# A change to a kernel

A Trainium2 kernel in raw Bass. Each change is traced through the code before it is run; then its result is given, and at the end why.

## The inputs

From the reference program:

~~~python
D_MODEL = 1024
BATCH = 1
SEQ = 256
DEPTH = 1
CHUNK = 64
EPS = 1e-6
N_BRANCH = 2
CONV_DIM = D_MODEL
CONV_WIDTH = 3
SSM_EXPAND = 2
D_SSM = SSM_EXPAND * D_MODEL
SSM_HEAD_DIM = 64
SSM_HEADS = D_SSM // SSM_HEAD_DIM
SSM_GROUPS = 8
SSM_STATE = 128
SSM_CONV_WIDTH = 4
SSM_CONV_DIM = D_SSM + 2 * SSM_GROUPS * SSM_STATE
DT_MIN = 1e-3
DT_MAX = 1e-1
D_FF = 4 * D_MODEL
N_MOD = 6
HEAD_DIM = 64
FOX_HEADS = 8
DIFF_HEADS = 4
FOX_WIDTH = FOX_HEADS * HEAD_DIM
DIFF_WIDTH = DIFF_HEADS * 2 * HEAD_DIM
MIX_WIDTH = FOX_WIDTH + DIFF_WIDTH
IN_WIDTH = 3 * FOX_WIDTH + FOX_HEADS + 3 * DIFF_WIDTH
D_FF_2 = ((8 * D_MODEL // 3 + 255) // 256) * 256
BLOCK_Q = 128
_drawn_inputs = setup_inputs
def setup_inputs(seed=0):
    out = dict(first_inputs(seed))
    for name, value in second_inputs(seed + 1).items():
        if name != "x":
            out[name + "_2"] = value
    return out
def setup_inputs(seed=0):
    import zlib
    import numpy as np
    out = dict(_drawn_inputs(seed))
    spreads = {}
    factors = {'ssm_conv_b': 8.0,
     'd_skip': 7.037,
     'ssm_norm_w': 3.275,
     'ln1_g_2': 8.0,
     'ln2_g_2': 8.0,
     'b_f_2': 8.0,
     'fox_qk_g_2': 8.0,
     'diff_qk_g_2': 8.0,
     'diff_lam_2': 3.197,
     'diff_norm_g_2': 26.428}
    for name, (base, spread) in spreads.items():
        noise = np.random.default_rng([zlib.crc32(name.encode()), seed]).standard_normal(out[name].shape)
        drawn = base * np.exp(spread * noise) if base else spread * noise
        out[name] = __import__('jax').numpy.asarray(drawn.astype(out[name].dtype))
    for name, factor in factors.items():
        out[name] = (out[name] * factor).astype(out[name].dtype)
    return out
~~~

## The kernel

This version passes the check below. Parts that the changes do not touch are left out, as marked.

~~~python
from contextlib import ExitStack
import numpy as np
import concourse.bass as bass
from concourse import mybir
F32 = mybir.dt.float32
F32R = mybir.dt.float32r
I32 = mybir.dt.int32
ALU = mybir.AluOpType
ACT = mybir.ActivationFunctionType
AX_X = mybir.AxisListType.X
P = 128
T = 256
TT = T // P
D = 1024
KB = D // P
CW = 256
NB = CW // P
DSSM = 2 * D
HEADS = 32
GROUPS = 8
HD = 64
DFF1 = 4 * D
DFF2 = 2816
EPS = 1e-6
NEG = -1.0e30
LAM_INIT = 0.2
NRAW, NHL, NACC, NF = 3, 3, 3, 4
NA0 = 2 * D // CW
U1, YC, YS, MG, U2, HID, U3, MX, U4, HID2 = 0, 8, 16, 32, 40, 48, 80, 88, 96, 104
class Step:
    def __init__(self, kind, j, part, kts, cols, act, kt0=0, k=0, nk=1):
        self.kind, self.j, self.part, self.kts, self.cols = kind, j, part, kts, cols
        self.act, self.kt0, self.k, self.nk = act, kt0, k, nk
        self.tokens_out = kind in ("dt", "fv", "dv", "fg")
        self.last = k == nk - 1
        self.g = None
        self.full = kts * cols == KB * CW
        self.tile = None
def plan():
    steps = []
    def add(kind, j, w, r0, rows, c0, cols, act, kt0=0, k=0, nk=1):
        steps.append(Step(kind, j, (w, r0, rows, c0, cols), rows // P, cols, act, kt0, k, nk))
    w_in = "w_in"
    GL, CB, CC, CX, Z, XBC = 0, 2 * D, 3 * D, 4 * D, 5 * D, 5 * D + DSSM
    DT = XBC + DSSM + 2 * GROUPS * P
# ... lines 46 to 94 left out
def tile_rows(w, part, kts):
    name, r0, rows, c0, cols = part
    return w[name][0][r0:r0 + rows, c0:c0 + cols].reshape(kts, P, cols).transpose(1, 0, 2).reshape(P, kts * cols)
N_VEC = 3 * HEADS + 8 + 4 * HD
# ... lines 99 to 120 left out
def build(nc, a, out):
    steps = plan()
    NS = len(steps)
    first = {}
    for n, s in enumerate(steps):
        first.setdefault((s.kind, s.j, s.k), n)
    start_of = {}
    for n, s in enumerate(steps):
        start_of.setdefault(s.kind, n)
    QK_ORDER = [(s.kind, s.j) for s in steps if s.kind in ("dq", "dk", "fq", "fk")]
    X0, C0, Z0, I0 = (start_of[k] for k in ("xbc", "cc", "z", "dq"))
    SCAN0 = C0 + 1
    NCOL = 12 * KB - NB * NA0
    XCOL = 2 * KB
    ACOL = NCOL - KB
    col_step = [1 + m if m < XCOL else SCAN0 + 17 + m - XCOL if m < ACOL else start_of["o2"] + 2 + m - ACOL
                for m in range(NCOL)]
    col_at = {n: m for m, n in enumerate(col_step)}
    MOD1_AT, MOD2_AT, MOD3_AT, MOD4_AT = (col_step[c - NB * NA0 - 1] + 3 for c in (48, 64, 88, 96))
    tick_at = {(I0 + slot // NB, slot % NB): m
               for m, slot in enumerate((6, 7, 9, 10, 14, 15, 16, 18, 20, 21, 22, 23, 24, 25))}
    LO_NB = 1
    last_ticks = range(len(tick_at), 21)
    stream = [("ada", n) for n in range(NA0)] + [("step", 0), ("step", 1)]
    for n in range(2, NS):
        stream.append(("step", n))
        if n - 4 in col_at:
            stream.append(("col", col_at[n - 4]))
    raw_stream = [item for item in stream if item[0] != "col"]
    raw_at = {item: r for r, item in enumerate(raw_stream)}
    with ExitStack() as ctx, ExitStack() as programs:
        def sb(name, shape, dt=F32, stack=ctx):
            return stack.enter_context(nc.sbuf_tensor(name, shape, dt))
        sems = {}
        class Sems:
            def __call__(self, name):
                if name not in sems:
                    sems[name] = ctx.enter_context(nc.semaphore(name))
                return sems[name]
        S = Sems()
# ... lines 161 to 181 left out
        stg = sb("stg", [P, 2, T + 3])
        cv = sb("cv", [P, 2, T])
        cct = sb("cct", [P, 2, T])
        gt = sb("gt", [P, 2, T])
# ... lines 186 to 189 left out
        DIAG = [diag_a[:, 0, :], diag_a[:, 1, :], diag_b[:, 0, :], diag_b[:, 1, :]]
# ... lines 191 to 200 left out
        EX = [ex[:, 0, :], ex[:, 1, :]] + [t_[:, :, :].rearrange("p a b -> p (a b)")[:, 0:3 * P] for t_ in (gt, cct)]
# ... lines 202 to 237 left out
        acc = [ctx.enter_context(nc.psum_tensor(f"acc{i}", [P, 512], F32)) for i in range(NACC)]
        M0, M1, M2, M3, M4 = (ctx.enter_context(nc.psum_tensor(f"m{i}", [P, 512], F32)) for i in range(5))
# ... lines 240 to 242 left out
        ssm_w = par[:, 2, :]
        SH = [mod[:, 0:8], mod[:, 24:32], None, mod[:, 48:56], mod[:, 72:80]]
        SCL = [mod[:, 8:16], mod[:, 32:40], None, mod[:, 56:64], mod[:, 80:88]]
        GATE = [mod[:, 16:24], mod[:, 40:48], mod[:, 64:72], mod[:, 88:96]]
        LN = [ln_cols[:, 0:8], ln_cols[:, 8:16], None, ln2_cols[:, 0:8], ln2_cols[:, 8:16]]
        NORM_U = [U1, U2, None, U3, U4]
        NEG_LAM = small[:, 0:1]
        def dest(i):
            for base, hi, lo, n0 in ((HID2, hidh, hidl, 0), (U4, uh, ul, 0), (MX, mxh, mxl, None), (U3, uh, ul, 0),
                                     (HID, hidh, hidl, 0), (U2, uh, ul, 0), (MG, ych, ycl, 0), (YS, ysh, ysl, 0),
                                     (YC, ych, ycl, 0), (U1, uh, ul, 0)):
                if i >= base:
                    b = i - base
                    if n0 is None:
                        b = (b + 4) % 8
                    return hi[:, b, :], lo[:, b, :]
        def operands(base):
            return {U1: (uh, ul), YC: (ych, ycl), YS: (ysh, ysl), MG: (ych, ycl), U2: (uh, ul), HID: (hidh, hidl),
                    U3: (uh, ul), MX: (mxh, mxl), U4: (uh, ul), HID2: (hidh, hidl)}[base]
        def raw_of(item, s=None):
            slot = raw_at[item] % NRAW
            return raw[:, slot, 0:s.kts, 0:s.cols] if s else raw[:, slot, :, :]
        def ada_of(n):
            return raw_of(("ada", n)).rearrange("p k c -> p (k c)").rearrange("p (b k) -> p b k", k=D)
        def wait_raw(eng, item):
            r = raw_at[item]
            eng.wait_ge(S(f"raw_in{r % NRAW}"), 16 * (r // NRAW + 1))
        N_CONST = 20
        def drained(s, nb):
            i = NB * s.j + nb
            if s.kind in ("dq", "dk", "fq", "fk"):
                return "qk_raw", NB * QK_ORDER.index((s.kind, s.j)) + nb + 1
            return {
                "dt": ("dt_z", nb + 1), "fg": ("fg_z", nb + 1), "xbc": ("cv_init", i + 1), "cc": ("cc_out", i + 1),
                "cx": ("cx_in", i + 1), "cb": ("f_ready", YC + i + 1), "gc": ("gate", i + 1), "gs": ("gate", 9 + i),
                "co": ("gate_used", i + 1), "so": ("gate_used", 9 + i), "z": ("sz_done", i + 1),
                "wo": ("x_ready", i + 1), "dn": ("x_ready", KB + i + 1), "o2": ("x_ready", 3 * KB + i + 1),
                "d2": ("x_ready", 4 * KB + i + 1), "up": ("relu", i + 1), "gt": ("silu_g", i + 1),
                "u2": ("f_ready", HID2 + i + 1), "dv": ("v_out", i + 1), "fv": ("v_out", 5 + i),
            }[s.kind]
        def product_with(w):
            return w // 2 if w < 8 else w - 4
        def product_of(w):
            return product_with(w) if 0 <= w < 16 and (w >= 8 or w % 2) else None
        def split_late(n):
            return I0 <= n < start_of["o2"]
        def z_blocks(zs):
            return range(NB * (zs - 5), NB * (zs - 4)) if 5 <= zs < 9 else range(8, 16) if zs == 9 else ()
        unfinished = [0]
        for s_ in steps:
            unfinished.append(unfinished[-1] + (not s_.last))
        def wait_step(eng, n):
            if steps[n].last:
                eng.wait_ge(S("acc_ready"), steps[n].g + NB)
            else:
                eng.wait_ge(S("part_done"), unfinished[n + 1])
        block = programs.enter_context(nc.Block())
        @block.sync
        def _(sp):
            sp.dma_start(cact[:, 0, :], a["c_rows"][0:1, :].to_broadcast([P, D])).then_inc(S("c_in"), 16)
            sp.dma_start(par_all[:, :], a["params"]).then_inc(S("par_in"), 16)
            for item in stream:
                kind, n = item
                if kind == "col":
                    if n == 0:
                        sp.wait_ge(S("pc"), N_CONST)
                    elif n == XCOL:
                        sp.wait_ge(S("y_done"), HEADS)
                    elif n == ACOL:
                        sp.wait_ge(S("pv_done"), 12)
                    if n >= 2:
                        sp.wait_ge(S("col_sum"), n - 1)
                    sp.dma_start(colw[:, n % 2, :], a["ada_cols"][n]).then_inc(S(f"col_in{n % 2}"), 16)
                    continue
                r = raw_at[item]
                if r >= NRAW:
                    before, b = raw_stream[r - NRAW]
                    if before == "step":
                        sp.wait_ge(S("lo_ready"), b + 1)
                    else:
                        sp.wait_ge(S("ada_sum"), b + 1)
                if kind == "step":
# ... lines 325 to 335 left out
            for b in range(KB):
                sp.wait_ge(S("x_ready"), 4 * KB + b + 1)
                sp.dma_start(out[:, b * T:(b + 1) * T], xT[:, b, :]).then_inc(S("out_done"), 16)
            sp.wait_ge(S("out_done"), 16 * KB)
        @block.gpsimd
        def _(pool):
            pool.memset(ident[:, :], 0.0).then_inc(S("pc"), 1)
            pool.memset(ones[:, :], 1.0).then_inc(S("pc"), 1)
            pool.memset(blk64[:, :], 0.0).then_inc(S("pc"), 1)
            pool.memset(tri[:, :], 1.0).then_inc(S("pc"), 1)
            pool.memset(min_st[:, :], 0.0).then_inc(S("pc"), 1)
            pool.memset(mask_ts[:, :], 0.0).then_inc(S("pc"), 1)
            pool.memset(eps[:, :], EPS).then_inc(S("pc"), 1)
            pool.memset(stg[:, :, 0:3], 0.0).then_inc(S("pc"), 1)
            distf = ex[:, 0, :]
            disti = ex[:, 1, :].bitcast(I32)
            pool.iota(disti[:, 0:P], pattern=[[1, P]], base=0, channel_multiplier=-1).then_inc(S("pc"), 1)
            pool.iota(disti[:, P:3 * P], pattern=[[1, T]], base=-P, channel_multiplier=-1).then_inc(S("pc"), 1)
            pool.wait_ge(S("pc"), 10)
            pool.affine_select(out=ident[:, :], in_=ident[:, :], compare_op=ALU.not_equal, fill=1.0, base=0,
                               pattern=[[-1, P]], channel_multiplier=1).then_inc(S("pc"), 1)
            for i, o in enumerate((0, HD)):
                pool.wait_ge(S("pc"), 11 + i)
                pool.memset(blk64[o:o + HD, o:o + HD], 1.0).then_inc(S("pc"), 1)
            pool.wait_ge(S("pc"), 13)
            pool.affine_select(out=tri[:, :], in_=tri[:, :], compare_op=ALU.is_ge, fill=0.0, base=0,
                               pattern=[[1, T]], channel_multiplier=-1).then_inc(S("pc"), 1)
            pool.affine_select(out=min_st[:, :], in_=min_st[:, :], compare_op=ALU.is_ge, fill=NEG, base=0,
                               pattern=[[1, T]], channel_multiplier=-1).then_inc(S("pc"), 1)
            pool.tensor_copy(distf, disti).then_inc(S("pc"), 1)
            pool.wait_ge(S("pc"), 16)
            for dst, src in ((mask_ts, mask_ts[:, :]), (dist_ts, distf)):
                pool.affine_select(out=dst[:, 0:P], in_=src[:, 0:P], compare_op=ALU.is_ge, fill=NEG, base=0,
                                   pattern=[[-1, P]], channel_multiplier=1).then_inc(S("pc"), 1)
                pool.affine_select(out=dst[:, P:3 * P], in_=src[:, P:3 * P], compare_op=ALU.is_ge, fill=NEG, base=P,
                                   pattern=[[-1, T]], channel_multiplier=1).then_inc(S("pc"), 1)
            def lo_part(i):
                hi, lo = dest(i)
                pool.wait_ge(S("act_hi"), i + 1)
                pool.tensor_tensor(lo, fr[:, i % NF, :], hi.bitcast(F32), ALU.subtract).then_inc(S("act_lo"), 1)
# ... lines 376 to 393 left out
            for n in range(NS):
# ... lines 395 to 407 left out
                if 0 <= zs < 8:
                    for nb in range(NB):
                        b = NB * zs + nb
                        pool.wait_ge(S("sz_done"), b + 1)
                        pool.wait_ge(S("yadd_done"), b + 1)
                        pool.tensor_tensor(xs[:, b, :], xs[:, b, :], gt[:, nb, :], ALU.mult).then_inc(S("yz_done"), 1)
                for b in z_blocks(zs):
                    lo_part(YS + b)
# ... lines 416 to 437 left out
        def _(act):
            def split_hi(n):
                s = steps[n]
                wait_raw(act, ("step", n))
                if n >= NHL:
                    wait_step(act, n - NHL)
                act.activation(w_hi[:, n % NHL, 0:s.kts, 0:s.cols], raw_of(("step", n), s), ACT.Copy)\
                   .then_inc(S("hi_ready"), 1)
            def hi_part(i, shift=None):
                hi, _ = dest(i)
                x = fr[:, i % NF, :]
                act.wait_ge(S("f_ready"), i + 1)
                if shift is None:
                    act.activation(hi, x, ACT.Copy).then_inc(S("act_hi"), 1)
                else:
                    act.activation(hi, x, ACT.Identity, bias=shift)
                    act.activation(x, x, ACT.Identity, bias=shift).then_inc(S("act_hi"), 1)
            def x_square(i):
                if i < KB:
                    act.wait_ge(S("x_in"), 16)
                else:
                    act.wait_ge(S("x_ready"), i + 1 - KB)
                if i >= 4:
                    act.wait_ge(S("xsum_done"), i - 3)
                act.activation(sq[:, i % 4, :], xT[:, i % KB, :], ACT.Square).then_inc(S("xsq"), 1)
            def log_exp_table():
                act.preload_act_table_set("natural_log_exp_and_others")
            def inverse_root(dst, sums, n, done):
                link(act.activation(dst, sums, ACT.Ln, bias=eps[:, :], scale=1.0 / n))
                act.activation(dst, dst, ACT.Exp, scale=-0.5).then_inc(S(done), 1)
            def x_root(n):
                log_exp_table()
                act.wait_ge(S("xsum_done"), KB * (n + 1))
                inverse_root(rt[:, 0, :], M4[:, 0:T], D, "xroot")
            def x_norm(n):
                if n:
                    x_root(n)
                if NORM_U[n] is not None:
                    for b in range(KB):
                        hi_part(NORM_U[n] + b, SH[n][:, b:b + 1] if b % 2 == 0 else None)
            chain = [0]
            def link(ins):
                chain[0] += 1
                ins.then_inc(S("act_chain"), 1)
                act.wait_ge(S("act_chain"), chain[0])
            def log1p_exp_parts(w, z, k):
                act.wait_ge(S(("dt_z", "fg_z")[k]), NB)
                link(act.activation(w[:, 0, :], z, ACT.Abs))
                act.activation(w[:, 1, :], w[:, 0, :], ACT.Exp, scale=-1.0).then_inc(S("sp_e"), 1)
                act.wait_ge(S("sp_w"), k + 1)
                act.activation(w[:, 3, :], w[:, 2, :], ACT.Ln).then_inc(S("sp_ln"), 1)
            act.wait_ge(S("pc"), N_CONST)
            act.wait_ge(S("par_in"), 16)
            act.wait_ge(S("c_in"), 16)
# ... lines 492 to 502 left out
            def attn_tick(m):
                if m < 16:
                    b, e = m % 2, EX[m % 4]
                    act.wait_ge(S("mx_done"), m + 1)
                    if m == 0:
                        act.wait_ge(S("col_sum"), ACOL)
                    if m >= 4:
                        act.wait_ge(S("tr_done"), product_with(m - 4) + 1)
# ... lines 511 to 515 left out
                if c is not None:
                    act.wait_ge(S("tr_done"), c + 1)
                    if c >= 2:
                        act.wait_ge(S("pv_done"), c - 1)
                    act.activation(sc[:, c % 2, :], M3[:, 0:3 * P], ACT.Copy).then_inc(S("pt_done"), 1)
                c = product_of(m - 4)
                if c is not None and c < 4:
                    act.wait_ge(S("o_copied"), c + 1)
                    act.activation(sq[:, 0, :], cv[:, c % 2, :], ACT.Square).then_inc(S("osq"), 1)
                c = product_of(m - 5)
                if c is not None and c < 4:
                    act.wait_ge(S("osum"), c + 1)
                    if c:
                        act.wait_ge(S("f_ready"), MX + c)
                    inverse_root(sq[:, 1, :], M0[:, 0:T], P, "oroot")
                if c is not None and c >= 4 and c % 2:
# ... lines 532 to 537 left out
            for n in range(NS):
# ... lines 539 to 555 left out
                for nb in range(NB):
                    bank = acc[(s.g + nb) % NACC]
                    ps, free = bank[:, 0:T], S(drained(s, nb)[0])
                    takes = s.last and s.kind in ("xbc", "cc", "gc", "z", "gs", "up", "dq", "dk", "fq", "fk", "fv",
                                                  "dv", "gt")
                    if takes:
                        act.wait_ge(S("acc_ready"), s.g + nb + 1)
                    elif pending:
                        hi_part(pending.pop())
                    if s.kind == "xbc":
                        i = NB * s.j + nb
                        fb = (i + 16) % 32
                        if i >= 2:
                            act.wait_ge(S("conv_done"), i - 1)
                            act.wait_ge(S("silu_done"), i - 1)
                        if i == 1:
                            act.wait_ge(S("c2_in"), 16)
                            act.activation(cact[:, 1, :], cact[:, 1, :], ACT.Silu).then_inc(S("cact"), 1)
                        act.activation(stg[:, i % 2, 3:T + 3], ps, ACT.Copy).then_inc(S("stg_ready"), 1)
                        act.activation(cv[:, i % 2, :], ps, ACT.Identity, bias=ssm_b[:, fb:fb + 1],
                                       scale=ssm_w[:, 96 + fb:97 + fb]).then_inc(free, 1)
                    if s.kind == "cc":
                        if s.j:
                            act.wait_ge(S("cx_in"), NB * (s.j - 1) + nb + 1)
                        act.activation(cct[:, nb, :], ps, ACT.Copy).then_inc(free, 1)
                    if s.kind in ("gc", "gs"):
                        c = (4 * (s.kind == "gs") + s.j) * NB + nb
                        if c >= NB:
                            act.wait_ge(S("gate_used"), c - NB + 1)
                        if c >= 8:
                            act.wait_ge(S("yz_done"), 16)
                        act.activation(gt[:, nb, :], ps, ACT.Sigmoid).then_inc(free, 1)
                    if s.kind == "z":
                        i = NB * s.j + nb
                        if i >= 2:
                            act.wait_ge(S("yz_done"), i - 1)
                        else:
                            act.wait_ge(S("gate_used"), 8)
                        act.activation(gt[:, nb, :], ps, ACT.Silu).then_inc(free, 1)
                    if s.kind == "up":
                        i = NB * s.j + nb
                        if i >= 2:
                            act.wait_ge(S("f_ready"), HID + i - 1)
                        act.activation(gt[:, nb, :], ps, ACT.Relu).then_inc(free, 1)
                    if s.kind == "gt":
                        i = NB * s.j + nb
                        if i >= 2:
                            act.wait_ge(S("f_ready"), HID2 + i - 1)
                        act.activation(gt[:, nb, :], ps, ACT.Silu).then_inc(free, 1)
                    if s.kind in ("dq", "dk", "fq", "fk"):
                        b = {"dq": 0, "dk": 4, "fq": 8, "fk": 12}[s.kind] + NB * s.j + nb
                        if nb == 0 and QK_ORDER.index((s.kind, s.j)):
                            act.wait_ge(S("qsum_done"), QK_ORDER.index((s.kind, s.j)))
                        act.activation(sq[:, 2 + nb, :], ps, ACT.Square).then_inc(S("qsq"), 1)
                        act.activation(qk[:, b, :], ps, ACT.Copy).then_inc(free, 1)
                    if s.kind in ("fv", "dv"):
                        o = (4 * (s.kind == "dv")) * P + s.j * CW
                        act.activation(v[:, nb, o:o + CW], ps, ACT.Copy).then_inc(free, 1)
                    prev = steps[n - 1].kind if n else ""
                    if nb == 0 and prev in ("dq", "dk", "fq", "fk"):
                        jq += 1
                        act.wait_ge(S("qsum_done"), jq)
                        if jq > 1:
                            act.wait_ge(S("qbc_done"), jq - 1)
                        act.activation(qs[:, :], M0[:, 0:8], ACT.Copy).then_inc(S("qsum_read"), 1)
                        act.wait_ge(S("qsum_read"), jq)
                        inverse_root(qr[:, :], qs[:, :], HD, "qroot")
                    if X0 <= n and NB * (n - X0) + nb - 1 in range(32):
                        i = NB * (n - X0) + nb - 1
                        fb = (i + 16) % 32
                        dst = xs[:, fb, :] if fb < 16 else bct[:, fb - 16, :]
                        act.wait_ge(S("conv_done"), i + 1)
                        act.activation(dst, cv[:, i % 2, :], ACT.Silu).then_inc(S("silu_done"), 1)
                    if takes and pending:
                        hi_part(pending.pop())
                    base = {"cb": YC, "so": MG, "up": HID, "u2": HID2}.get(s.kind)
                    if base is not None and s.last:
                        pending.append(base + NB * s.j + nb)
                    for kind, norm in (("wo", 1), ("dn", 2), ("o2", 4)):
                        if s.kind == kind and s.last:
                            x_square(KB * norm + NB * s.j + nb)
                    q = NB * (n - SCAN0) + nb
                    if 0 <= q < HEADS:
                        if q % 4 == 0:
                            g = q // 4
                            act.wait_ge(S("scores"), g + 1)
                            if g == 0:
                                act.wait_ge(S("col_sum"), XCOL)
                            if g >= 2:
                                act.wait_ge(S("mul_done"), 4 * (g - 1))
                            act.activation(sc[:, g % 2, :], M3[:, 0:3 * P], ACT.Copy).then_inc(S("sc_done"), 1)
                        act.wait_ge(S("seg_done"), q + 1)
                        if q >= 2:
                            act.wait_ge(S("y_done"), q - 1)
                        act.activation(ex[:, q % 2, :], seg[:, q % 2, :], ACT.Exp).then_inc(S("exp_done"), 1)
                    if (n, nb) in tick_at:
                        attn_tick(tick_at[n, nb])
                    if split_late(n) and nb == 0:
                        split_hi(n + 2)
                if s.kind == "dt":
                    log1p_exp_parts(dtr[:, 1:6, :], dtr[:, 0, :], 0)
                if s.kind == "fg":
                    log1p_exp_parts(dtr[:, 1:6, 0:16], dtr[:, 0, 0:16], 1)
                for b in z_blocks(zs):
# ... lines 660 to 673 left out
        def _(pe):
            free = {}
            def take(bank):
                if bank in free:
                    pe.wait_ge(S(free[bank][0]), free[bank][1])
            pe.wait_ge(S("pc"), N_CONST)
            def x_sum(i):
                b = i % KB
                if b == 0:
                    take("M4")
                pe.wait_ge(S("xsq"), i + 1)
                pe.matmul(M4[:, 0:T], ones[:, :], sq[:, i % 4, :], start=(b == 0), stop=(b == KB - 1))\
                  .then_inc(S("xsum_done"), 1)
                if b == KB - 1:
                    free["M4"] = ("xroot", i // KB + 1)
            for i in range(KB):
                x_sum(i)
            def product(n, nb):
                s = steps[n]
                g = s.g + nb
                H, L = operands(s.act)
# ... lines 695 to 724 left out
            def scan_slot(q):
                if q % 4 == 0 and q < HEADS:
# ... lines 727 to 730 left out
                    B, C = bct[:, g, :], bct[:, GROUPS + g, :]
# ... lines 732 to 753 left out
            def x_transpose(i):
                bank = ("M3", "M4")[i % 2]
                pe.wait_ge(S("silu_done"), 16 + i + 1)
                take(bank)
                b = (M3, M4)[i % 2]
                for t in range(TT):
                    ins = pe.transpose(b[:, t * P:(t + 1) * P], xs[:, i, t * P:(t + 1) * P], ident[:, :])
                ins.then_inc(S("xs_t"), 1)
                free[bank] = ("xdt_done", i + 1)
            def z_spread(g, name):
                take(name)
                pe.wait_ge(S("zroot"), g // 4 + 1)
                for t in range(TT):
                    ins = pe.matmul({"M3": M3, "M4": M4}[name][:, t * P:(t + 1) * P],
                                    zr[:, g, t:t + 1].to_broadcast([P, P]), ident[:, :], start=True, stop=True)
                ins.then_inc(S("zbc_done"), 1)
                free[name] = ("f_ready", YS + NB * (g + 1))
            def attn_tick(m):
# ... lines 772 to 806 left out
                if c is not None:
                    pe.wait_ge(S("pt_done"), c + 1)
                    pt = sc[:, c % 2, :]
                    pe.wait_ge(S("v_out"), NB * (c // 2 + 1 if c < 4 else 2 + c // 4))
                    if c < 4:
                        lo_, n_, o = 512 + c * P, P, 0
# ... lines 813 to 919 left out
        def _(dve):
            chain = [0]
            def link(ins):
                chain[0] += 1
                ins.then_inc(S("dve_chain"), 1)
                dve.wait_ge(S("dve_chain"), chain[0])
            def split_lo(n):
                s = steps[n]
                dve.wait_ge(S("hi_ready"), n + 1)
                hi, lo = (w[:, n % NHL, 0:s.kts, 0:s.cols] for w in (w_hi, w_lo))
                dve.tensor_tensor(lo, raw_of(("step", n), s), hi.bitcast(F32), ALU.subtract).then_inc(S("lo_ready"), 1)
            def f_slot(i):
                if i >= NF:
                    dve.wait_ge(S("act_lo"), i - NF + 1)
                return fr[:, i % NF, :]
            def make_gain(n):
                link(dve.scalar_tensor_tensor(gain[:, n, :], SCL[n], 1.0, LN[n], ALU.add, ALU.mult))
            def x_norm(n):
                dve.wait_ge(S("xroot"), n + 1)
                for b in range(KB):
                    if NORM_U[n] is None:
                        dve.scalar_tensor_tensor(xT[:, b, :], xT[:, b, :], final_w[:, b:b + 1], rt[:, 0, :], ALU.mult,
                                                 ALU.mult).then_inc(S("x_ready"), 1)
                    else:
                        i = NORM_U[n] + b
                        f = f_slot(i)
                        ins = dve.scalar_tensor_tensor(f, xT[:, b, :], gain[:, n, b:b + 1], rt[:, 0, :], ALU.mult,
                                                       ALU.mult)
                        if b % 2:
                            link(ins)
                            ins = dve.tensor_scalar(f, f, SH[n][:, b:b + 1], None, ALU.add)
                        ins.then_inc(S("f_ready"), 1)
            def softplus(w, z, k, sign):
                dve.wait_ge(S("sp_e"), k + 1)
                link(dve.tensor_scalar(w[:, 2, :], w[:, 1, :], 1.0, None, ALU.add))
                dve.tensor_scalar(w[:, 4, :], w[:, 2, :], -1.0, None, ALU.add).then_inc(S("sp_w"), 1)
                dve.wait_ge(S("sp_w"), k + 1)
                link(dve.tensor_tensor(w[:, 4, :], w[:, 1, :], w[:, 4, :], ALU.subtract))
                link(dve.reciprocal(w[:, 0, :], w[:, 2, :]))
                link(dve.tensor_tensor(w[:, 4, :], w[:, 4, :], w[:, 0, :], ALU.mult))
                dve.wait_ge(S("sp_ln"), k + 1)
                link(dve.tensor_tensor(w[:, 4, :], w[:, 4, :], w[:, 3, :], ALU.add))
                link(dve.tensor_scalar(w[:, 0, :], z, sign, 0.0, ALU.mult, ALU.max))
                link(dve.tensor_tensor(w[:, 4, :], w[:, 4, :], w[:, 0, :], ALU.add))
            def early_ada(n):
                wait_raw(dve, ("ada", n))
                if n == 0:
                    dve.wait_ge(S("cact"), 1)
                for b in range(NB):
                    w, c = ada_of(n)[:, b, :], NB * n + b
                    ins = dve.tensor_tensor_reduce(w, w, cact[:, 0, :], 1.0, ada_b[:, c:c + 1], ALU.mult, ALU.add,
                                                   mod[:, c:c + 1])
                ins.then_inc(S("ada_sum"), 1)
            dve.wait_ge(S("pc"), N_CONST)
            dve.wait_ge(S("par_in"), 16)
            for n in range(3):
# ... lines 976 to 992 left out
            split_lo(0)
            dve.wait_ge(S("ada_sum"), NA0)
            make_gain(0)
            x_norm(0)
# ... lines 997 to 1012 left out
            def attn_tick(m):
                c = product_of(m - 6)
                if c is not None and c < 4:
                    dve.wait_ge(S("oroot"), c + 1)
                    dve.scalar_tensor_tensor(f_slot(MX + c), cv[:, c % 2, :], small[:, 8:9], sq[:, 1, :], ALU.mult,
                                             ALU.mult).then_inc(S("f_ready"), 1)
                w = m - 1
                if 0 <= w < 16:
# ... lines 1021 to 1029 left out
                if m < 16:
                    b = m % 2
                    bank = (M1, M2)[b]
                    L = seg[:, b, :]
# ... lines 1034 to 1046 left out
                if c is not None and c < 4:
                    dve.wait_ge(S("pv_done"), c + 1)
                    dve.tensor_copy(cv[:, c % 2, :], M4[:, 0:T]).then_inc(S("o_copied"), 1)
                if c is not None and c >= 4 and c % 2:
                    dve.wait_ge(S("pv_done"), c + 1)
                    dve.tensor_copy(f_slot(MX + 4 + (c - 4) // 2), M4[:, 0:T]).then_inc(S("f_ready"), 1)
            def link_l(ins, m):
                ins.then_inc(S("l_done"), 1)
                dve.wait_ge(S("l_done"), m + 1)
            jq = 0
            for n in range(NS):
                s = steps[n]
                if n + 2 < NS and not split_late(n):
                    split_lo(n + 2)
                if n == MOD1_AT:
                    dve.wait_ge(S("col_sum"), 48 - NB * NA0)
                    make_gain(1)
                if n == MOD2_AT:
                    dve.wait_ge(S("col_sum"), 64 - NB * NA0)
                    make_gain(3)
                if n == MOD3_AT:
                    dve.wait_ge(S("col_sum"), 88 - NB * NA0)
                    make_gain(4)
                if n == MOD4_AT:
                    dve.wait_ge(S("col_sum"), 96 - NB * NA0)
                for nb in range(NB):
                    bank = acc[(s.g + nb) % NACC]
                    ps, free = bank[:, 0:T], S(drained(s, nb)[0])
                    ready = lambda: dve.wait_ge(S("acc_ready"), s.g + nb + 1)
                    if s.kind == "dt":
                        ready()
                        dve.tensor_tensor(dtr[:, 0, nb * HEADS:(nb + 1) * HEADS], bank[:, 0:HEADS], hb[:, 0, :],
                                          ALU.add).then_inc(free, 1)
                    if s.kind == "fg":
                        ready()
                        dve.tensor_tensor(dtr[:, 0, nb * 8:(nb + 1) * 8], bank[:, 0:8], bf[:, :], ALU.add).then_inc(free, 1)
                    if s.kind == "xbc":
                        i = NB * s.j + nb
                        fb = (i + 16) % 32
                        dve.wait_ge(S("stg_ready"), i + 1)
                        dve.wait_ge(free, i + 1)
                        for tap in (2, 1, 0):
                            ins = dve.scalar_tensor_tensor(cv[:, i % 2, :], stg[:, i % 2, tap:tap + T],
                                                           ssm_w[:, 32 * tap + fb:32 * tap + fb + 1], cv[:, i % 2, :],
                                                           ALU.mult, ALU.add)
                            if tap:
                                link(ins)
                        ins.then_inc(S("conv_done"), 1)
                    slot = NB * (n - X0) + nb
                    if 18 <= slot < 34:
                        i = slot - 18
                        dve.wait_ge(S("xs_t"), i + 1)
                        dve.tensor_tensor(xdt[:, :, i * P:(i + 1) * P].rearrange("p t (h d) -> p t h d", d=HD),
                                          (M3, M4)[i % 2][:, 0:T].rearrange("p (t h d) -> p t h d", t=TT, d=HD),
                                          dt_sb[:, :, 2 * i:2 * i + 2].unsqueeze(3).to_broadcast([P, TT, 2, HD]),
                                          ALU.mult).then_inc(S("xdt_done"), 1)
                    if s.kind == "cx":
                        ready()
                        if s.j == 0 and nb == 0:
                            dve.wait_ge(S("silu_done"), 32)
                        b = NB * s.j + nb
                        dve.wait_ge(S("cc_out"), b + 1)
                        dve.tensor_tensor(stg[:, nb, 3:T + 3], ps, cct[:, nb, :], ALU.mult).then_inc(free, 1)
                        dve.wait_ge(free, b + 1)
                        link(dve.tensor_scalar(cv[:, nb, :], stg[:, nb, 3:T + 3], conv_w[:, 16 + b:17 + b], None, ALU.mult))
                        link(dve.scalar_tensor_tensor(cv[:, nb, :], stg[:, nb, 2:T + 2], conv_w[:, 8 + b:9 + b],
                                                      cv[:, nb, :], ALU.mult, ALU.add))
                        dve.scalar_tensor_tensor(cv[:, nb, :], stg[:, nb, 1:T + 1], conv_w[:, b:b + 1], cv[:, nb, :],
                                                 ALU.mult, ALU.add).then_inc(S("cx_done"), 1)
                    if s.kind == "cb":
# ... lines 1117 to 1119 left out
                        dve.wait_ge(S("cx_done"), NB * s.j + nb + 1)
                        dve.tensor_tensor(f, ps, cv[:, nb, :], ALU.mult).then_inc(S("f_ready"), 1)
                    if s.kind == "co":
                        ready()
                        dve.wait_ge(S("gate"), NB * s.j + nb + 1)
                        dve.tensor_tensor(mc[:, NB * s.j + nb, :], ps, gt[:, nb, :], ALU.mult).then_inc(S("gate_used"), 1)
                    if s.kind == "so" and s.last:
                        ready()
                        dve.wait_ge(S("gate"), 8 + NB * s.j + nb + 1)
                        dve.tensor_tensor(cv[:, nb, :], ps, gt[:, nb, :], ALU.mult).then_inc(S("gate_used"), 1)
                        dve.wait_ge(S("gate_used"), 8 + NB * s.j + nb + 1)
                        i = MG + NB * s.j + nb
                        dve.tensor_tensor(f_slot(i), cv[:, nb, :], mc[:, NB * s.j + nb, :], ALU.add)\
                           .then_inc(S("f_ready"), 1)
                    for kind, gate in (("wo", 0), ("dn", 1), ("o2", 2), ("d2", 3)):
                        if s.kind == kind and s.last:
                            ready()
                            b = NB * s.j + nb
                            dve.scalar_tensor_tensor(xT[:, b, :], ps, GATE[gate][:, b:b + 1], xT[:, b, :], ALU.mult,
                                                     ALU.add).then_inc(S("x_ready"), 1)
                    if s.kind == "up":
                        i = HID + NB * s.j + nb
                        dve.wait_ge(S("relu"), NB * s.j + nb + 1)
                        dve.tensor_tensor(f_slot(i), gt[:, nb, :], gt[:, nb, :], ALU.mult).then_inc(S("f_ready"), 1)
                    if s.kind == "u2":
                        i = HID2 + NB * s.j + nb
                        ready()
                        dve.wait_ge(S("silu_g"), NB * s.j + nb + 1)
                        dve.tensor_tensor(f_slot(i), ps, gt[:, nb, :], ALU.mult).then_inc(S("f_ready"), 1)
                    q = NB * (n - SCAN0) + nb
                    if 0 <= q < HEADS + 2:
                        seg_slot(q)
                    prev = steps[n - 1] if n else None
                    if nb == 1 and prev and prev.kind in ("dq", "dk", "fq", "fk"):
                        dve.wait_ge(S("qbc_done"), jq)
                        base, gcol = {"dq": (0, small[:, 7:8]), "dk": (4, qk_gain[:, 3:4]), "fq": (8, small[:, 6:7]),
                                      "fk": (12, qk_gain[:, 1:2])}[prev.kind]
                        for half in range(NB):
# ... lines 1158 to 1177 left out
                    if n == X0 + 2 and nb == 0:
                        dve.wait_ge(S("ac_done"), 1)
                        dve.tensor_scalar(nac[:, :, :].rearrange("p a b -> p (a b)"), M3[:, 0:TT * HEADS], -1.0, None,
                                          ALU.mult).then_inc(S("nac_done"), 1)
                if s.kind == "dt":
                    softplus(dtr[:, 1:6, :], dtr[:, 0, :], 0, 1.0)
                    flat = lambda t_: t_[:, :, :].rearrange("p a b -> p (a b)")
                    link(dve.tensor_copy(flat(dt_sb), dtr[:, 5, :]))
                    dve.tensor_tensor(dta[:, :, :], dt_sb[:, :, :], nega[:, :].unsqueeze(1).to_broadcast([P, TT, HEADS]),
                                      ALU.mult).then_inc(S("dta_done"), 1)
                if s.kind == "fg":
                    softplus(dtr[:, 1:6, 0:16], dtr[:, 0, 0:16], 1, -1.0)
                    dve.tensor_copy(nlf[:, :, :].rearrange("p a b -> p (a b)"), dtr[:, 5, 0:16])\
                       .then_inc(S("nlf_done"), 1)
                zs = n - Z0
                for b in z_blocks(zs):
                    g = b // NB
                    bank = M3 if zs == 9 and g % 2 else M4
                    dve.wait_ge(S("zbc_done"), g + 1)
                    dve.scalar_tensor_tensor(f_slot(YS + b), xs[:, b, :], norm_w[:, b:b + 1], bank[:, 0:T], ALU.mult,
                                             ALU.mult).then_inc(S("f_ready"), 1)
                if n - 1 in col_at:
                    m = col_at[n - 1]
                    c = NB * NA0 + m
                    if c == 48:
                        dve.wait_ge(S("cact"), 2)
                    dve.wait_ge(S(f"col_in{m % 2}"), 16 * (m // 2 + 1))
                    w = colw[:, m % 2, :]
                    dve.tensor_tensor_reduce(w, w, cact[:, int(c >= 48), :], 1.0, ada_b[:, c:c + 1], ALU.mult, ALU.add,
                                             mod[:, c:c + 1]).then_inc(S("col_sum"), 1)
                if s.kind == "wo" and s.j == 3:
                    x_norm(1)
                if s.kind == "dn" and s.j == 3 and s.last:
                    x_norm(2)
                    x_norm(3)
                if s.kind == "fv" and s.j == 1:
                    for m in last_ticks:
                        attn_tick(m)
                if s.kind == "o2" and s.j == 3:
                    x_norm(4)
def kernel(**inputs):
    import numpy as _np
    import concourse.bacc as _bacc
    from concourse import mybir as _mybir
    from concourse.bass_utils import run_bass_kernel_spmd as _run
    nc = _bacc.Bacc("TRN2", target_bir_lowering=False, num_devices=1, dynamic_dma_scratch_size=1024)
# ... lines 1224 to 1238 left out
    for name, x in laid.items():
        x = _np.ascontiguousarray(x)
        arrays[f"in_{name}"] = x
        args[name] = nc.dram_tensor(f"in_{name}", x.shape, _mybir.dt.from_np(x.dtype), kind="ExternalInput").ap()
    out = nc.dram_tensor("out", (P, KB * T), F32, kind="ExternalOutput").ap()
# ... lines 1244 to 1247 left out
~~~

## The check

Each version is built for the chip and then run in the instruction-level simulator with its race detector on. The run must end, and the outputs must be finite and agree with the reference within bounds. A version can fail by a data race, a semaphore race, a deadlock, NaN or inf, wrong values, a read of memory that it has not written, or a refusal by the build. The simulator fills memory that was never written with NaN and refuses most reads of bytes that still belong to an earlier tile.

## Change 1, to the kernel above

~~~diff
--- before.py
+++ after.py
@@ -131,12 +131,16 @@
     X0, C0, Z0, I0 = (start_of[k] for k in ("xbc", "cc", "z", "dq"))
     SCAN0 = C0 + 1
     NCOL = 12 * KB - NB * NA0
-    XCOL = 2 * KB
     ACOL = NCOL - KB
-    col_step = [1 + m if m < XCOL else SCAN0 + 17 + m - XCOL if m < ACOL else start_of["o2"] + 2 + m - ACOL
-                for m in range(NCOL)]
-    col_at = {n: m for m, n in enumerate(col_step)}
-    MOD1_AT, MOD2_AT, MOD3_AT, MOD4_AT = (col_step[c - NB * NA0 - 1] + 3 for c in (48, 64, 88, 96))
+    U0, W0 = start_of["up"], start_of["dn"]
+    col_step = [SCAN0 + 17 + m if m < W0 - SCAN0 - 17 else W0 + (m - (W0 - SCAN0 - 17)) // 2 if m < ACOL
+                else start_of["o2"] + 2 + m - ACOL for m in range(NCOL)]
+    col_at = {}
+    for m, n in enumerate(col_step):
+        col_at.setdefault(n, []).append(m)
+    assert col_step[40 - NB * NA0 - 1] + 2 < U0 and col_step[ACOL - 1] + 1 < start_of["dq"]
+    MOD1_AT, MOD4_AT = (col_step[c - NB * NA0 - 1] + 2 for c in (40, 96))
+    MOD2_AT = W0
     tick_at = {(I0 + slot // NB, slot % NB): m
                for m, slot in enumerate((6, 7, 9, 10, 14, 15, 16, 18, 20, 21, 22, 23, 24, 25))}
     LO_NB = 1
@@ -144,8 +148,8 @@
     stream = [("ada", n) for n in range(NA0)] + [("step", 0), ("step", 1)]
     for n in range(2, NS):
         stream.append(("step", n))
-        if n - 4 in col_at:
-            stream.append(("col", col_at[n - 4]))
+        for m in col_at.get(n - 4, ()):
+            stream.append(("col", m))
     raw_stream = [item for item in stream if item[0] != "col"]
     raw_at = {item: r for r, item in enumerate(raw_stream)}
     with ExitStack() as ctx, ExitStack() as programs:
@@ -273,11 +277,11 @@
             if s.kind in ("dq", "dk", "fq", "fk"):
                 return "qk_raw", NB * QK_ORDER.index((s.kind, s.j)) + nb + 1
             return {
-                "dt": ("dt_z", nb + 1), "fg": ("fg_z", nb + 1), "xbc": ("cv_init", i + 1), "cc": ("cc_out", i + 1),
+                "dt": ("dt_z", nb + 1), "fg": ("fg_z", nb + 1), "xbc": ("conv_done", i + 1), "cc": ("cc_out", i + 1),
                 "cx": ("cx_in", i + 1), "cb": ("f_ready", YC + i + 1), "gc": ("gate", i + 1), "gs": ("gate", 9 + i),
                 "co": ("gate_used", i + 1), "so": ("gate_used", 9 + i), "z": ("sz_done", i + 1),
                 "wo": ("x_ready", i + 1), "dn": ("x_ready", KB + i + 1), "o2": ("x_ready", 3 * KB + i + 1),
-                "d2": ("x_ready", 4 * KB + i + 1), "up": ("relu", i + 1), "gt": ("silu_g", i + 1),
+                "d2": ("x_ready", 4 * KB + i + 1), "up": ("f_ready", HID + i + 1), "gt": ("silu_g", i + 1),
                 "u2": ("f_ready", HID2 + i + 1), "dv": ("v_out", i + 1), "fv": ("v_out", 5 + i),
             }[s.kind]
         def product_with(w):
@@ -306,7 +310,6 @@
                 if kind == "col":
                     if n == 0:
                         sp.wait_ge(S("pc"), N_CONST)
-                    elif n == XCOL:
                         sp.wait_ge(S("y_done"), HEADS)
                     elif n == ACOL:
                         sp.wait_ge(S("pv_done"), 12)
@@ -566,14 +569,12 @@
                         i = NB * s.j + nb
                         fb = (i + 16) % 32
                         if i >= 2:
-                            act.wait_ge(S("conv_done"), i - 1)
                             act.wait_ge(S("silu_done"), i - 1)
                         if i == 1:
                             act.wait_ge(S("c2_in"), 16)
                             act.activation(cact[:, 1, :], cact[:, 1, :], ACT.Silu).then_inc(S("cact"), 1)
-                        act.activation(stg[:, i % 2, 3:T + 3], ps, ACT.Copy).then_inc(S("stg_ready"), 1)
                         act.activation(cv[:, i % 2, :], ps, ACT.Identity, bias=ssm_b[:, fb:fb + 1],
-                                       scale=ssm_w[:, 96 + fb:97 + fb]).then_inc(free, 1)
+                                       scale=ssm_w[:, 96 + fb:97 + fb]).then_inc(S("cv_init"), 1)
                     if s.kind == "cc":
                         if s.j:
                             act.wait_ge(S("cx_in"), NB * (s.j - 1) + nb + 1)
@@ -596,7 +597,7 @@
                         i = NB * s.j + nb
                         if i >= 2:
                             act.wait_ge(S("f_ready"), HID + i - 1)
-                        act.activation(gt[:, nb, :], ps, ACT.Relu).then_inc(free, 1)
+                        act.activation(gt[:, nb, :], ps, ACT.Relu).then_inc(S("relu"), 1)
                     if s.kind == "gt":
                         i = NB * s.j + nb
                         if i >= 2:
@@ -640,7 +641,7 @@
                             g = q // 4
                             act.wait_ge(S("scores"), g + 1)
                             if g == 0:
-                                act.wait_ge(S("col_sum"), XCOL)
+                                act.wait_ge(S("pc"), N_CONST)
                             if g >= 2:
                                 act.wait_ge(S("mul_done"), 4 * (g - 1))
                             act.activation(sc[:, g % 2, :], M3[:, 0:3 * P], ACT.Copy).then_inc(S("sc_done"), 1)
@@ -1059,16 +1060,12 @@
                 if n + 2 < NS and not split_late(n):
                     split_lo(n + 2)
                 if n == MOD1_AT:
-                    dve.wait_ge(S("col_sum"), 48 - NB * NA0)
+                    dve.wait_ge(S("col_sum"), 40 - NB * NA0)
                     make_gain(1)
                 if n == MOD2_AT:
-                    dve.wait_ge(S("col_sum"), 64 - NB * NA0)
-                    make_gain(3)
-                if n == MOD3_AT:
-                    dve.wait_ge(S("col_sum"), 88 - NB * NA0)
-                    make_gain(4)
+                    dve.wait_ge(S("col_sum"), 48 - NB * NA0)
                 if n == MOD4_AT:
-                    dve.wait_ge(S("col_sum"), 96 - NB * NA0)
+                    dve.wait_ge(S("col_sum"), NCOL)
                 for nb in range(NB):
                     bank = acc[(s.g + nb) % NACC]
                     ps, free = bank[:, 0:T], S(drained(s, nb)[0])
@@ -1083,15 +1080,15 @@
                     if s.kind == "xbc":
                         i = NB * s.j + nb
                         fb = (i + 16) % 32
-                        dve.wait_ge(S("stg_ready"), i + 1)
-                        dve.wait_ge(free, i + 1)
+                        dve.wait_ge(S("cv_init"), i + 1)
                         for tap in (2, 1, 0):
-                            ins = dve.scalar_tensor_tensor(cv[:, i % 2, :], stg[:, i % 2, tap:tap + T],
-                                                           ssm_w[:, 32 * tap + fb:32 * tap + fb + 1], cv[:, i % 2, :],
+                            o = 3 - tap
+                            ins = dve.scalar_tensor_tensor(cv[:, i % 2, o:T], ps[:, 0:T - o],
+                                                           ssm_w[:, 32 * tap + fb:32 * tap + fb + 1], cv[:, i % 2, o:T],
                                                            ALU.mult, ALU.add)
                             if tap:
                                 link(ins)
-                        ins.then_inc(S("conv_done"), 1)
+                        ins.then_inc(free, 1)
                     slot = NB * (n - X0) + nb
                     if 18 <= slot < 34:
                         i = slot - 18
@@ -1140,7 +1137,7 @@
                     if s.kind == "up":
                         i = HID + NB * s.j + nb
                         dve.wait_ge(S("relu"), NB * s.j + nb + 1)
-                        dve.tensor_tensor(f_slot(i), gt[:, nb, :], gt[:, nb, :], ALU.mult).then_inc(S("f_ready"), 1)
+                        dve.tensor_tensor(f_slot(i), ps, gt[:, nb, :], ALU.mult).then_inc(S("f_ready"), 1)
                     if s.kind == "u2":
                         i = HID2 + NB * s.j + nb
                         ready()
@@ -1196,8 +1193,7 @@
                     dve.wait_ge(S("zbc_done"), g + 1)
                     dve.scalar_tensor_tensor(f_slot(YS + b), xs[:, b, :], norm_w[:, b:b + 1], bank[:, 0:T], ALU.mult,
                                              ALU.mult).then_inc(S("f_ready"), 1)
-                if n - 1 in col_at:
-                    m = col_at[n - 1]
+                for m in col_at.get(n - 1, ()):
                     c = NB * NA0 + m
                     if c == 48:
                         dve.wait_ge(S("cact"), 2)
@@ -1208,6 +1204,9 @@
                 if s.kind == "wo" and s.j == 3:
                     x_norm(1)
                 if s.kind == "dn" and s.j == 3 and s.last:
+                    dve.wait_ge(S("col_sum"), ACOL)
+                    make_gain(3)
+                    make_gain(4)
                     x_norm(2)
                     x_norm(3)
                 if s.kind == "fv" and s.j == 1:
~~~

### Trace

1. Hunks in order.
 - Column schedule: `XCOL` goes; `col_step`, `col_at` (now lists), MOD1/2/4 and an assert change; MOD3 goes.
 - `stream`: several `col` items may follow one step.
 - `drained`: xbc moves to `conv_done`, up moves to `f_ready`.
 - SP: column 0 waits `pc` and `y_done`.
 - ACT xbc: no `stg` copy and no `conv_done` wait; `cv_init` is incremented explicitly.
 - ACT up: increments `relu`.
 - ACT scan g==0: waits `pc` instead of `col_sum`.
 - DVE MOD waits: 40, 48, NCOL. DVE xbc: taps read `ps` in PSUM. DVE up: `ps` times `gt`.
 - DVE columns: a loop over the list; `make_gain(3)`, `make_gain(4)` move to the end of dn.

2. Convolution values. The old tap read `stg[tap:tap+T]` with x stored from column 3 after three zeros, so output t took x[t-(3-tap)]. The new one adds `ps[:, 0:T - o]` into `cv[..., o:T]` with o = 3-tap. For tap 2, o=1 and output t takes x[t-1]; for tap 0, o=3. Columns below o previously gained zero. The values agree.

3. Operand legality. Each tap has one PSUM tensor (`ps`) and one SBUF tensor (`cv`); the pointer scalar `ssm_w` does not count. The Trainium skill's PSUM page allows a Vector instruction one PSUM tensor input. The output is fp32 in SBUF. In up, `ps` is PSUM and `gt` is SBUF. relu(x)·x equals relu(x)². Both are legal and equal in value.

4. Is `cv[i%2]` reused too early without the `conv_done` wait? For i=2, ACT waits `silu_done` 1, the Silu of i=0, which itself waited `conv_done` 1. For i=31 it waits `silu_done` 30, which covers conv 29, the last user of slot 1. The removed wait was implied by the remaining one.

5. PSUM bank sharing in xbc. ACT reads the bank, then increments `cv_init`; DVE waits `cv_init` i+1 before its taps, so the two reads of one bank are not concurrent. The last tap increments `free`, which is `S("conv_done")`, and `drained` names the same pair to PE. ACT no longer increments `free` there, so there is no double count. The other `acc` tensors are full 2 KiB banks.
 `stg` is next written in cx by DVE itself; its zero columns 0:3 come from the Pool memset behind `pc`, on which DVE waits.

6. Does the later drain deadlock? PE slot j needs conv j-3. That conv needs ACT's `cv_init` j-3, which needs the Silu of j-5, issued at ACT slot j-4 after conv j-5. No term reaches j. DVE also stops at slot i+18 for `xs_t`, after its own conv. So `x_transpose(i)` must precede PE product slot i+22 (formerly i+24, through ACT's wait on conv i-2). Its placement is in left-out lines. Its input is ready after ACT slot i+17, so a natural placement leaves room, but printed lines do not settle it. `ac_done`, awaited after conv 4, similarly must precede product slot 8; its call is unseen too.

7. up. ACT relu i increments `relu`; DVE waits `relu` i+1, reads `ps`, and increments `f_ready` to HID+i+1, exactly the number `drained` gives. i=0 gives 49, i=31 gives 80. ACT rewrites `gt[nb]` after `f_ready` HID+i-1, which is the product i-2. DVE `f_slot` for i needs `act_lo` of i-4. ACT's pending `hi_part` of i-4 is popped at slot i-3 after PE product i-3, which needs the drain of i-6. The chain goes backward only.

8. Column numbers. NA0=8, so NCOL=80, ACOL=72, and m is column c-16. `plan` is partly left out. Widths and handlers suggest from C0: cc, cx, cb 12 steps, gc/co 8, z 8, gs 4, so 8, wo 4, up 16, dn 16. Then U0=C0+44, W0=C0+60, dq=C0+76, and SCAN0+17=C0+18. The first branch covers 42 columns, m=0..41 at C0+18..C0+59. m=42,43 fall at W0 and m=70,71 at W0+14. Assert: m=23 is at C0+41, and +2 gives C0+43 < C0+44; W0+15 < W0+16. Both hold by one step under this count, which supports the count.

9. Are the modulation values ready?
 - GATE0 is c 16..23, m 0..7, summed by DVE by C0+26; wo reads it from C0+40.
 - SH1/SCL1 end at c=39, m=23, summed at the end of DVE step C0+42; MOD1_AT = C0+43 waits `col_sum` 24, and `x_norm(1)` runs at the end of C0+43.
 - GATE1 ends at m=31, summed at C0+50; MOD2_AT=W0 waits 32.
 - Gains 3 and 4 need c up to 87, m=71. `col_at.get(n - 1)` handles it at n=W0+15, and that loop stands above the dn block that waits ACOL.
 - GATE3 ends at m=79, step o2+9, summed at o2+10; MOD4_AT=o2+11 waits 80.

10. The `col_sum` wait formerly preceded the first wo. Now wo j=0 reads `mod[:,16:24]` with no `col_sum` wait before it. Is this an unsynchronised same-engine read? The skill's VectorE page warns that DVE issue order alone does not make a read-after-write safe. Between C0+26 and C0+40, however, DVE executes `dve.wait_ge(S("gate_used"), 8 + ...)` on its own later products in the so steps. The PSUM page describes the Vector queue as strict FIFO with engine-attached completion updates, and `ada_sum` already covers two reductions with the last one's increment. Those later waits order the gate sums.

11. SP and the column buffer. Column 0 follows raw step C0+22 and waits `y_done` 32, the same stream place that old column 16 had. Raw steps through SCAN0+21 are already loaded, enough for the scan ending near SCAN0+16. For m=43, SP waits `col_sum` 42, so m=41 in the same half is finished; DVE sums it at step W0, while m=43 is used at W0+1. For m=71 it waits 70, reached at DVE step W0+14. The preceding raw W0+18 needs `lo_ready` W0+16, made at DVE step W0+13. No cycle appears. `col_in` thresholds still use m//2+1 and each parity has one load in flight.

12. Scratch sharing. The old ACT wait on `col_sum` 16 protected scan scratch from early columns; none now exists before `y_done` 32. `pc` still covers Pool's use of `ex`. Attention still waits ACOL at ACT m==0, and DVE has waited ACOL at dn's end before its ticks. Column 72 still waits `pv_done` 12. ACT reads of SH1, SH3 and SH4 follow `f_ready`, posted after DVE's column waits. `gain` writes are linked.

13. Weighing. The riskiest new access is the DVE tap read of the accumulator bank; `dve.wait_ge(S("cv_init"), i + 1)` and the `conv_done` drain close it. The GATE0 read is closed by the `gate_used` waits. What remains open is the unseen placement of PE transposes and of the `ac_done` work against the tighter drain, and the inferred step counts. No printed line gives a failure, so a pass is forecast.

Verdict before the run: it passes the check (chance of passing: 84 in 100).

### Result

The version passed the check. It also gave the right result on a Trainium2 chip.

## Why change 1 passed

A near version deadlocked:

~~~text
DeadlockException: Deadlock detected!
simulate(): machine quiescent with 27 timeline(s) still parked — deadlock:
  core 0 I-12100: parked on SemWait { wait: SyncWait { sync_type: semaphore, id: 113, ant_name: Some("col_sum"), wait_mode: sem_ge_imm, wait_value: Some(72), wait_reg: None }, receive_overhead_ns: 7 }
  core 0 I-2118: parked on SemWait { wait: SyncWait { sync_type: semaphore, id: 115, ant_name: Some("x_ready"), wait_mode: sem_ge_imm, wait_value: Some(15), wait_reg: None }, receive_overhead_ns: 4 }
[cut]
~~~

From that version to this one:

~~~diff
--- before.py
+++ after.py
@@ -141,5 +141,5 @@
     assert col_step[40 - NB * NA0 - 1] + 2 < U0 and col_step[ACOL - 1] + 1 < start_of["dq"]
     MOD1_AT, MOD4_AT = (col_step[c - NB * NA0 - 1] + 2 for c in (40, 96))
-    MOD2_AT, MOD3_AT = W0, start_of["dq"] - 1
+    MOD2_AT = W0
     tick_at = {(I0 + slot // NB, slot % NB): m
                for m, slot in enumerate((6, 7, 9, 10, 14, 15, 16, 18, 20, 21, 22, 23, 24, 25))}
@@ -1065,8 +1065,4 @@
                 if n == MOD2_AT:
                     dve.wait_ge(S("col_sum"), 48 - NB * NA0)
-                if n == MOD3_AT:
-                    dve.wait_ge(S("col_sum"), ACOL)
-                    make_gain(3)
-                    make_gain(4)
                 if n == MOD4_AT:
                     dve.wait_ge(S("col_sum"), NCOL)
@@ -1209,4 +1205,7 @@
                     x_norm(1)
                 if s.kind == "dn" and s.j == 3 and s.last:
+                    dve.wait_ge(S("col_sum"), ACOL)
+                    make_gain(3)
+                    make_gain(4)
                     x_norm(2)
                     x_norm(3)
~~~

The tightest place is the last column before attention. By the printed formulas and an inferred step count, m=71 has `col_step` W0+14. `for m in col_at.get(n - 1, ()):` therefore sums it at the bottom of Vector step W0+15, the last dn step. Only then does `col_sum` reach ACOL = 72. The passing version puts `dve.wait_ge(S("col_sum"), ACOL)` and both `make_gain` calls below that loop, inside `if s.kind == "dn" and s.j == 3 and s.last`, so the engine has already issued the sum it waits for, and `x_norm(3)` follows with its gain ready.

The near version set `MOD3_AT` to `start_of["dq"] - 1`, the same step, and waited for ACOL at its top. The increment lay behind the wait on the same in-order engine. Its message shows this: a wait on `col_sum` for 72. The second line waits for `x_ready` 15, which is KB + 6 + 1, the first block of dn j=3, which Vector never reached. That waiter is likely `x_square` on ACT; the message names no engine.

The rule, that a wait must follow its own engine's increment, comes from the code and the message, with the strict FIFO queue from the skill's PSUM page. The convolution and `up` reads of PSUM hold by `cv_init`, `relu` and the renamed drains.

The trace in hindsight. The forecast was right. Step 9 decided it: it puts the sum of m=71 at n=W0+15 and notes that the loop "stands above the dn block that waits ACOL". Step 13 named the tap read as riskiest, while the near version broke at the ACOL wait that step 9 had closed. Step 6 left open the `x_transpose` and `ac_done` placement, and step 8 inferred the step counts from partly unseen `plan`; step 12 read the purpose of the old `col_sum` wait without the aliases shown. The simulator pass settles that no deadlock or detected race arises there; the chip result is right as well. The inferred counts agree with `x_ready` 15 in the near run.

To carry over. When summing work is rescheduled within an engine's unrolled loop, find the step and the position inside it where the last increment is issued, and check that the same engine's wait for that count stands below it.
